# A change to a kernel

A Trainium2 kernel in Tile. Each change is traced through the code before it is run; then its result is given, and at the end why.

## The inputs

From the reference program:

~~~python
D_MODEL = 1024
BATCH = 1
SEQ = 1024
DEPTH = 2
DEC_BATCH = 1
DEC_SEQ = 32
PAST_LEN = 256
CHUNK = 64
N_MIXERS = 2
N_SGU_LAYERS = (DEPTH + 1) // 2
N_POOL_LAYERS = DEPTH // 2
D_SGU = 2 * D_MODEL
SGU_GROUPS = 8
SGU_GROUP_DIM = D_SGU // SGU_GROUPS
SGU_LEN = 128
POOL_WINDOWS = (2, 4, 8, 16)
POOL_GROUPS = len(POOL_WINDOWS)
POOL_GROUP_DIM = D_MODEL // POOL_GROUPS
POOL_MAX_W = max(POOL_WINDOWS)
POOL_STATE = POOL_MAX_W - 1
D_FF = 4 * D_MODEL
N_MOD = 6
EPS = 1e-6
kernel_name = "hybrid_sgu_pool_stream_encoder_step"
_drawn_inputs = setup_inputs
def setup_inputs(seed: int = 0) -> dict:
    key = jax.random.key(seed)
    ks = jax.random.split(key, 20)
    f32 = jnp.float32
    nrm = lambda k, shape, s=1.0: (jax.random.normal(k, shape, f32) * s)
    return {
        "x_prompt": nrm(ks[0], (BATCH, SEQ, D_MODEL)),
        "x_sample": nrm(ks[1], (DEC_BATCH, DEC_SEQ, D_MODEL)),
        "cache_pool": nrm(ks[2], (N_POOL_LAYERS, DEC_BATCH, POOL_STATE, D_MODEL)),
        "c_prompt": nrm(ks[3], (BATCH, D_MODEL)),
        "c_sample": nrm(ks[4], (DEC_BATCH, D_MODEL)),
        "g_norm": 1.0 + nrm(ks[5], (DEPTH, 4, D_MODEL), 0.05),
        "w_ada": nrm(ks[6], (DEPTH, D_MODEL, N_MOD * D_MODEL), 0.5 * D_MODEL ** -0.5),
        "b_ada": nrm(ks[7], (DEPTH, N_MOD * D_MODEL), 0.02),
        "sgu_w_in": nrm(ks[8], (N_SGU_LAYERS, D_MODEL, 2 * D_SGU), D_MODEL ** -0.5),
        "sgu_g_v": 1.0 + nrm(ks[9], (N_SGU_LAYERS, D_SGU), 0.05),
        "sgu_w_s": nrm(ks[10], (N_SGU_LAYERS, SGU_GROUPS, SGU_LEN, SGU_LEN), SGU_LEN ** -0.5),
        "sgu_b_s": 1.0 + nrm(ks[11], (N_SGU_LAYERS, SGU_GROUPS, SGU_LEN), 0.1),
        "sgu_w_out": nrm(ks[12], (N_SGU_LAYERS, D_SGU, D_MODEL), D_SGU ** -0.5),
        "pool_w_grp": nrm(ks[13], (N_POOL_LAYERS, POOL_GROUPS, POOL_GROUP_DIM, POOL_GROUP_DIM), POOL_GROUP_DIM ** -0.5),
        "pool_scale": 1.0 + nrm(ks[14], (N_POOL_LAYERS, D_MODEL), 0.1),
        "ffn_w_up": nrm(ks[15], (DEPTH, D_MODEL, D_FF), D_MODEL ** -0.5),
        "ffn_w_down": nrm(ks[16], (DEPTH, D_FF, D_MODEL), D_FF ** -0.5),
    }
def setup_inputs(seed=0):
    import zlib
    import numpy as np
    out = dict(_drawn_inputs(seed))
    spreads = {}
    factors = {}
    for name, (base, spread) in spreads.items():
        noise = np.random.default_rng([zlib.crc32(name.encode()), seed]).standard_normal(out[name].shape)
        drawn = base * np.exp(spread * noise) if base else spread * noise
        out[name] = __import__('jax').numpy.asarray(drawn.astype(out[name].dtype))
    for name, factor in factors.items():
        out[name] = (out[name] * factor).astype(out[name].dtype)
    return out
~~~

## The kernel

This version passes the check below. Parts that the changes do not touch are left out, as marked.

~~~python
from collections import deque
from contextlib import ExitStack
import concourse.bass as bass
import concourse.tile as tile
from concourse import mybir
from concourse.masks import make_identity
from concourse._compat import with_exitstack
F32 = mybir.dt.float32
F32R = mybir.dt.float32r
AF = mybir.ActivationFunctionType
ALU = mybir.AluOpType
AX = mybir.AxisListType
P = 128
D = 1024
KB = D // P
# ... lines 16 to 20 left out
HALO = 16
NV = 2
TILES = [(0, 384, 0), (384, 384, 0), (768, 256, DEC)]
NT = len(TILES)
# ... lines 25 to 39 left out
    b_ada,
    sgu_w_in,
    sgu_g_v,
    sgu_w_s,
    sgu_b_s,
    sgu_w_out,
    pool_w_grp,
    pool_scale,
    ffn_w_up,
    ffn_w_down,
    y_prompt,
    y_sample,
    state_pool_prompt,
    state_sgu_sample,
    state_pool_sample,
):
    nc = tc.nc
    act = nc.scalar.activation
    mm = nc.tensor.matmul
    time = {"pe": 0.0, "dve": 0.0}
    def tick(us):
        time["pe"] += us
        time["dve"] = max(time["dve"], time["pe"] - 4.0)
    def on_dve(op, fixed, rate):
        def run(out, *args, **kw):
            n = 1
            for k in out.shape[1:]:
                n *= k
            time["dve"] += fixed + n / rate
            return op(out, *args, **kw)
        return run
    tt = on_dve(nc.vector.tensor_tensor, 0.07, 950.0)
    stt = on_dve(nc.vector.scalar_tensor_tensor, 0.13, 950.0)
    ts = on_dve(nc.vector.tensor_scalar, 0.13, 1900.0)
    turn32 = on_dve(nc.vector.transpose, 0.06, 880.0)
    def pool(name, **kw):
        return ctx.enter_context(tc.tile_pool(name=name, bufs=1, reuse_waits="tile", **kw))
    const = pool("const")
    work = pool("work")
    psum = pool("psum", space=bass.MemoryType.PSUM)
    dram = pool("dram", space=bass.MemoryType.DRAM)
    ncol = [p + s for _, p, s in TILES]
    segs = [
        [(0, p, 0)] + ([(p, s, 1)] if s else []) for _, p, s in TILES
    ]
    hh = [None] * NT
    hl = [None] * NT
    def acc_tile(t):
        where = const if t < NT - 1 else work
        kw = {} if t < NT - 1 else {"tag": "acc", "bufs": 1}
        return where.tile([P, KB, HALO + ncol[t]], F32, name=f"acc{t}", **kw)
# ... lines 91 to 96 stand in the diff
    make_identity(nc, ident)
    onesr = const.tile([P, P], F32R, name="ones")
    ones = onesr.bitcast(F32)
    quad = const.tile([P, 32], F32, name="quad")
    nc.vector.tensor_reduce(
        out=quad, in_=ident.rearrange("p (c m) -> p m c", m=32), op=ALU.add, axis=AX.X
    )
    part = const.tile([P, 4, NV, 8], F32, name="part")
    inv = const.tile([P, 32], F32, name="inv")
    epsT = const.tile([P, 1], F32, name="eps")
    nc.vector.memset(epsT, EPS * D / P)
    for i in range(16):
        nc.vector.memset(inv[:, i : i + 1], 1.0 / (i + 1))
    def A(t, kb, c0=0, w=None):
        w = ncol[t] - c0 if w is None else w
        return acc[t][:, kb, HALO + c0 : HALO + c0 + w]
    def room(part, t, name, dtype=F32):
        return work.tile([P, KB, ncol[t]], dtype, tag=f"h{part}{t}", bufs=1, name=name)
    def ps_up(name):
        return psum.tile([P, 512], F32, tag="pu", bufs=2, name=name)
    def ps_dn(name):
        return psum.tile([P, 512], F32, tag="pd", bufs=3, name=name)
    def ps_ms(name):
        return psum.tile([P, 512], F32, tag="pm", bufs=3, name=name)
    def t_m(name):
        return work.tile([P, 384], F32, tag="m", bufs=3, name=name)
    def t_c(name):
        return work.tile([P, 384], F32, tag="c", bufs=3, name=name)
    def t_hid(kind, name, dtype=F32R):
        return work.tile([P, 384], dtype, tag="h" + kind, bufs=5, name=name)
    def t_st(name):
        return work.tile([P, 4], F32, tag="st", bufs=6, name=name)
    junk1 = t_st("junk")[:, 0:1]
    def t_x(name, shape):
        return work.tile(shape, F32, tag="x3", bufs=3, name=name)
    def t_raw(name):
        return work.tile([P, 1024], F32, tag="raw", bufs=RAW_SLOTS, name=name)
    one = t_hid("h", "one", F32)
    nc.vector.memset(one[:, :P], 1.0)
    nc.vector.tensor_copy(onesr, one[:, :P])
    rows = [
        [(g_norm.rearrange("l f (k p) -> (l f k) p", p=P), 64)],
        [(b_ada.rearrange("l (k p) -> (l k) p", p=P), 96)],
        [
            (c_prompt.rearrange("o (k p) -> (o k) p", p=P), 8),
            (c_sample.rearrange("o (k p) -> (o k) p", p=P), 8),
            (pool_scale.rearrange("o (k p) -> (o k) p", p=P), 8),
            (sgu_g_v.rearrange("o (k p) -> (o k) p", p=P), 16),
        ],
    ]
    vec_rows = [t_hid("l", f"row{i}", F32) for i in range(3)]
# ... lines 148 to 151 left out
    def load_vectors(queue, i, part):
        at = sum(k for _, k in rows[i][: part.start])
        for ap, k in rows[i][part]:
            queue.dma_start(vec_rows[i][at : at + k, :P], ap)
            at += k
    csil = const.tile([P, KB, NV], F32, name="csil")
    csil32 = work.tile([P, NV, 256], F32, tag="aa", bufs=2, name="csil32").rearrange(
        "p v (k m) -> p (v k) m", m=32
    )[:, 0:KB, :]
# ... lines 161 to 164 left out
        raw = vec_rows[2]
# ... lines 166 to 171 left out
        for raw, v in zip(vec_rows, vecs):
# ... lines 173 to 193 left out
    def add_ada(l, j):
        sl, q = j // 2, j % 2
        ada_last[(l, sl)] = len(stream)
        stream.append(
            (
                "ada",
# ... lines 200 to 206 left out
    ada_last = {}
    slots = deque(range(LENT - W_SLOTS, LENT))
    slots.rotate(LENT + 4)
    lent = {"left": LENT, "called": False}
    held = {}
# ... lines 212 to 225 left out
    def w_free(key):
        for i in held.pop(key):
            if i >= 0 and lent["called"]:
                lent["left"] -= 1
            else:
                slots.append(i)
    def w_call():
        lent["called"] = True
        for i in [i for i in slots if i >= 0]:
            slots.remove(i)
            lent["left"] -= 1
    def w_back():
        assert not lent["left"]
        lent.update(left=LENT, called=False)
        ring.clear()
        slots.extend(range(LENT))
    def add_wide(l, j):
        sl, q = j // 4, j % 4
        ada_last[(l, 2 * sl)] = ada_last[(l, 2 * sl + 1)] = len(stream)
# ... lines 245 to 254 left out
    def add_x(b):
        if b < 8:
            ap = x_prompt[0, b * P : (b + 1) * P, :]
        else:
            ap = x_sample[0]
        stream.append(("x", b, ap, None))
    def v_item(p, q):
        return (
            ("v", p, q),
            sgu_w_in[0][q * 256 : (q + 1) * 256, SGU + p * 512 : SGU + (p + 1) * 512].rearrange(
                "(k p) f -> p k f", p=P
            ),
            (2, 512),
        )
    def w_vpiece(p):
        for q in range(4):
            add_w(*v_item(p, q))
    def w_groups(n):
        gs, _ = mixes[n]
        for g in gs:
            for k in range(2):
                f = 2 * g + k
                add_w(
                    ("u", n, g, k),
                    sgu_w_in[0][:, f * P : (f + 1) * P].rearrange("(k p) f -> p k f", p=P),
                    (8, P),
                )
        for q in range(2):
            for g in gs:
                add_w(
                    ("o", n, g, q),
                    sgu_w_out[0][g * 256 : (g + 1) * 256, q * 512 : (q + 1) * 512].rearrange(
                        "(k p) d -> p k d", p=P
                    ),
                    (2, 512),
                )
    def w_upair(p):
        for j in range(4):
            f = 4 * p + j
            add_w(
                ("up", ("u", p), j),
                sgu_w_in[0][:, f * P : (f + 1) * P].rearrange("(k p) f -> p k f", p=P),
                (8, P),
                ("one", "two")[j % 2],
            )
        for q in range(4):
            add_w(
                ("dn", ("u", p), q),
                sgu_w_out[0][p * 512 : (p + 1) * 512, q * 256 : (q + 1) * 256].rearrange(
                    "(j p) d -> p j d", p=P
                ),
                (4, 256),
# ... lines 307 to 317 stand in the diff
                ("up", n, j),
                ffn_w_up[l][:, f * P : (f + 1) * P].rearrange("(k p) f -> p k f", p=P),
                (8, P),
                ("one", "two")[j % 2] if tiles == PAIR else "w",
            )
            if j % 2 == 1:
                one_ada()
        w = 256 // m
        for q in range(4 * m):
            add_w(
                ("dn", n, q),
                ffn_w_down[l][c * 512 : (c + m) * 512, q * w : (q + 1) * w].rearrange(
                    "(j p) d -> p j d", p=P
                ),
                (4 * m, w),
                "seven" if tiles == PAIR and (l, c) in SEVEN else "w",
            )
            one_ada()
    every = list(range(NT))
    PAIR = every[:2]
    passes = [(0, 0, [0], 1), (0, 0, [1], 1)]
    passes += [(0, c, PAIR, 1) for c in range(1, 8)]
    passes += [(0, c, [NT - 1], 2) for c in (0, 2, 4, 6)]
    passes += [(1, 0, [0], 1), (1, 0, [1], 1)]
    passes += [(1, c, PAIR, 1) for c in range(1, 8)]
# ... lines 343 to 349 stand in the diff
            add, l, j = rest.pop(0)
            add(l, j)
    for b in range(3):
        add_x(b)
    for q in range(4):
        for j in (8 + 2 * q, 9 + 2 * q, 2 * q, 2 * q + 1):
            add_ada(0, j)
        add_w(*v_item(0, q))
        if q == 0:
            for b in range(3, 6):
                add_x(b)
    first_ada = len(stream)
    for q in range(4):
        add_w(*v_item(1, q))
        if q < 3:
            add_x(6 + q)
    rest += [(add_ada, 0, j) for j in range(16, 40)] + [(add_wide, 0, j) for j in range(40, 48)]
    some_ada(8)
    for p in range(2, 4):
        w_vpiece(p)
        some_ada(8)
    rest += [(add_wide, 1, j) for j in (*range(8, 16), *range(8), *range(16, 48))]
    mixes = [((4, 5), every[:1]), ((6, 7), every[:1]), ((0, 1), every[2:]), ((2, 3), every[2:])]
    mixes += [((4, 5), every[1:]), ((6, 7), every[1:])]
    for n in range(len(mixes)):
        w_groups(n)
        if n == 1:
            for p in UPAIRS:
                w_upair(p)
                some_ada(3)
        if n > 3:
# ... lines 381 to 389 stand in the diff
    worder = [s[1] for s in stream if s[0] in ("w", "one", "two", "seven")]
    wpos = {k: i for i, k in enumerate(worder)}
    for _, key, _, _ in [s for s in stream if s[0] == "two"]:
        for x in ("A1", "A22", "S31", "S24"):
            wpos[("up", key[1], key[2] // 2, x)] = wpos[key]
    for _, key, _, _ in [s for s in stream if s[0] == "seven"]:
        for x in ("A1", "A22", "S31", "S24"):
            wpos[(*key, x)] = wpos[key]
    raws = {}
    loads = {}
    landed = {}
    LANDING = 5.0
    last_copy = [None]
    def behind_copy():
        return ExitStack() if last_copy[0] is None else tc.issue_after(last_copy[0])
    state = {"kept": 0, "issued": 0, "next": 0, "raw": 0, "used": 0, "folds": 0}
    deferred = []
    def in_raw(k):
        kind, key = stream[k][:2]
        return kind != "x" and not (kind == "ada" and k < first_ada)
    x_rows = [
        room("h", t, f"x_rows{t}")
        .rearrange("p k n -> p (k n)")
        .rearrange("p (b k n) -> p b k n", k=KB, n=P if t < NT - 1 else 32)
        for t in range(NT)
    ]
    junk = room("l", NT - 1, "xsq")
    def issue():
        while state["issued"] < len(stream):
            k = state["issued"]
            kind, key, ap, shape = stream[k]
            if in_raw(k):
                if state["raw"] == RAW_SLOTS:
                    return
                state["raw"] += 1
                r = t_raw(f"raw{k}")
            elif kind == "x":
                r = x_rows[min(key // 3, NT - 1)]
                r = r[:, key % 3] if key < 6 else r
            else:
                r = w_tile(f"raw{k}")
            if kind == "x" and key < 6:
                i = nc.sync.dma_start(r, ap.rearrange("t (k n) -> t k n", n=P))
            elif kind == "x":
                for j in range(ap.shape[0] // 32):
                    for a in range(4):
                        i = nc.sync.dma_start(
                            r[32 * a : 32 * a + 32, 4 * (key - 6) + j],
                            ap[32 * j : 32 * j + 32].rearrange("s (k a m) -> s a k m", a=4, m=32)[:, a],
                        )
            else:
                i = nc.sync.dma_start(r.rearrange("p (a b) -> p a b", a=shape[0]), ap)
# ... lines 442 to 444 left out
            state["issued"] += 1
# ... lines 446 to 458 left out
    def quads(n, j, r1, r2):
# ... lines 460 to 463 left out
        def second():
# ... lines 465 to 467 left out
            for at, x in ((512, a21), (0, a11)):
                w = slice(at, at + 512)
# ... lines 470 to 472 left out
        def third():
# ... lines 474 to 476 left out
            state["raw"] -= 1
        def fourth():
            w_split(key("A22"), a22, 512)
            state["raw"] -= 1
        subs.extend([(2, first), (2, second), (2, third), (1, fourth)])
    def sevens(key, r):
# ... lines 483 to 502 left out
        def fourth():
            parts("A22", a22, 256)
            state["raw"] -= 1
# ... lines 506 to 533 left out
        slot = {1: (0, 0), 2: (1, 1), 4: (2, 2), 5: (3, 3)}.get(which)
# ... lines 535 to 546 left out
    def do_ada_pe(l, sl, q, r):
        if q == 0:
            ada_acc[0] = ps_ms(f"ada{l}_{sl}")
# ... lines 550 to 581 left out
                work.tile([P, 512], F32, tag="aa", bufs=2, name=f"aa{l}_{sl}_{w}_{i}")
# ... lines 583 to 585 left out
        aa = ada_acc[0]
# ... lines 587 to 599 left out
    def turn_sums(l, sl, r, w, aa):
        ns = w // 256
        i = sl * ns % 4
        if i == 0 and state["folds"]:
# ... lines 604 to 616 left out
        state["folds"] = 1
        def fold():
            state["folds"] = 0
            pa = ps_ms(f"ada{l}_{sl}")
# ... lines 621 to 634 left out
    def defer(step, us=None):
        at = 0.0 if us is None else max(time["pe"], time["dve"]) + us
        deferred.append((at, step))
    def run_deferred(force=False):
        n = len(deferred)
        while n > 0 and (force or deferred[0][0] <= time["pe"]):
# ... lines 641 to 644 left out
    def x_turn(b, r):
        t = b // 3
        c0 = (b - 3 * t) * P
        for half in range(2):
# ... lines 649 to 652 left out
            dst = acc[t][:, half * 4 : half * 4 + 4, HALO + c0 : HALO + c0 + P]
# ... lines 654 to 667 left out
    def stream_ready():
        k = state["next"]
        if k >= len(stream):
            return False
        if subs:
            return len(slots) - state["kept"] >= subs[0][0]
        return len(slots) - state["kept"] >= {"w": 2, "one": 2, "two": 2, "seven": 1}.get(stream[k][0], 0)
    def stream_step():
        if not subs and stream[state["next"]][0] == "one":
            issue()
            state["next"] += 1
        k = state["next"]
# ... lines 680 to 682 left out
        if kind in ("two", "seven"):
# ... lines 684 to 688 left out
            if not subs:
                state["next"] += 1
# ... lines 691 to 704 left out
        elif kind == "ada":
# ... lines 706 to 712 left out
        state["next"] += 1
        if in_raw(k):
            state["raw"] -= 1
        issue()
    def stream_waits():
        kind, key = stream[state["next"]][:2]
        main = kind in ("w", "one", "two", "seven")
        near = main and wpos[key] <= state["used"] + 2
        if last_copy[0] is not None and not near and time["pe"] < landed.get(state["next"], 1e9):
            return True
        if main:
            return bool(fillers) and wpos[key] > state["used"] + 5 and time["dve"] > time["pe"] + 1.0
        return kind in ("ada", "wide") and time["dve"] > time["pe"] + 0.5
    def need_w(key):
        state["used"] = max(state["used"], wpos[key])
        while key not in witem:
# ... lines 729 to 731 left out
    def need_ada(l, which):
        k = max(ada_last[(l, which * 4 + i)] for i in range(4))
        while state["next"] <= k:
# ... lines 735 to 743 left out
    def pull(force=False):
# ... lines 745 to 751 left out
        else:
            f = next((f for f in list(fillers)[:2] if open_(f)), None)
            if f is None:
                return False
        try:
            step = next(f[1])
# ... lines 758 to 765 left out
    def weave(streams=1):
        if streams:
            n = 0
            run_deferred()
            while n < streams and stream_ready() and not stream_waits():
                turn = bool(subs) and stream[state["next"]][0] == "wide"
                stream_step()
                n += not turn
        while time["dve"] < time["pe"] - slack[0] and fillers:
            if not pull():
                break
    def finish(tag):
        while any(f[0] == tag for f in fillers):
# ... lines 779 to 801 left out
    class Stat:
        def __init__(self, t, tag, split=True, small=False):
            self.t, self.tag, self.n, self.split, self.small = t, tag, ncol[t], split, small
            self.todo = []
        def square_small(self, k, src):
# ... lines 807 to 817 left out
            if k + w == KB:
# ... lines 819 to 822 left out
        def add_small(self):
            while self.todo:
# ... lines 825 to 834 left out
        def square(self, k, src=None):
# ... lines 836 to 865 left out
            if k + w == KB and self.split:
# ... lines 867 to 887 left out
    def residual(st, l, cf, tag, out, store=True, stat=True, loads=None, r=None, small=False):
        t = st.t
        n = ncol[t]
        xos = {}
        def load(k2):
            xos[k2] = t_x(f"xo_{tag}_{k2}", [P, 2, n])
            i = nc.sync.dma_start(xos[k2], xd[t][:, 2 * k2 : 2 * k2 + 2, :])
            if loads is not None:
                loads.append(i.ins)
        if r is None:
            got = []
            yield from st.finish(got)
            r = got[0]
        st2 = Stat(t, tag + "x", small=small)
        for half in range(2):
            for k2 in (2 * half, 2 * half + 1):
                load(k2)
            for k2 in (2 * half, 2 * half + 1):
# ... lines 906 to 917 left out
                a = acc[t][:, 2 * k2 : 2 * k2 + 2, HALO:]
# ... lines 919 to 922 left out
        if store:
            nc.sync.dma_start(xd[t], acc[t][:, :, HALO:])
        out.append(st2)
    def modulate(st, l, cf, sh, keep=False):
        t = st.t
        got = []
        yield from st.finish(got)
        yield from apply(t, l, cf, sh, got[0])
    def apply(t, l, cf, sh, r, keep=False):
        hh[t] = room("h", t, f"hh{l}_{cf}_{t}", F32R)
        hl[t] = room("l", t, f"hl{l}_{cf}_{t}", F32R)
        parts = [[(k, *seg) for seg in segs[t]] for k in range(KB)]
        if keep and len(segs[t]) == 1:
            parts = [parts[k] + parts[k + 1] for k in range(0, KB, 2)]
        for part in parts:
            xs = []
            for k, c0, w, v in part:
                x = A(t, k, c0, w)
                a = t_m(f"mt{t}_{k}_{v}")[:, :w] if keep else x
                stt(
                    out=a,
                    in0=x,
                    scalar=coef[:, l, cf, v, k : k + 1],
                    in1=r[:, c0 : c0 + w],
                    op0=ALU.mult,
                    op1=ALU.mult,
                )
                xs.append(a)
            if keep:
                yield False
            for i, (a, (k, c0, w, v)) in enumerate(zip(xs, part)):
                if keep and i > 0:
                    yield False
                b = mod[:, l, sh * 8 + k, v : v + 1]
                act(out=hh[t][:, k, c0 : c0 + w], in_=a, func=AF.Identity, bias=b, scale=1.0)
            for a, (k, c0, w, v) in zip(xs, part):
                stt(
                    out=hl[t][:, k, c0 : c0 + w],
                    in0=a,
                    scalar=mod[:, l, sh * 8 + k, v : v + 1],
                    in1=hh[t][:, k, c0 : c0 + w].bitcast(F32),
                    op0=ALU.add,
                    op1=ALU.subtract,
                )
            yield False
    def first_norm(t):
        n = ncol[t]
        nb = 3
        cp = t_c(f"r_h0_{t}")
        got = []
        yield from spread(t, ssx[:, 3 * t : 3 * t + nb], f"h0_{t}", got, cp)
        act(out=cp[:, :n], in_=got[0][:, :n], func=AF.Copy)
        yield "statistics"
        yield from apply(t, 0, 0, 0, cp, keep=True)
    def last_first_norm(t):
        for j in range(ncol[t] // 32):
            turn32(acc[t][:, :, HALO + 32 * j : HALO + 32 * j + 32], x_rows[t][:, j])
        yield False
        st = Stat(t, f"h0_{t}")
        for k in range(KB):
            st.square(k)
        yield False
        got = []
        yield from st.finish(got)
        yield "statistics"
        yield from apply(t, 0, 0, 0, got[0], keep=True)
    def products(ps, n, terms, of=None):
# ... lines 990 to 996 left out
    def v_mm(ps, p, b, ks):
# ... lines 998 to 1001 left out
        for k in ks:
            wh, wl = need_w(("v", p, k // 2))
            o = (k % 2) * 512
            if b == 8:
# ... lines 1006 to 1008 left out
                mm(ps[: 2 * m, :], a, wl[:, o : o + 512], start=False, stop=k == KB - 1)
# ... lines 1010 to 1014 left out
            a_l = hl[t][:, k, c0 : c0 + m]
            mm(ps[:m, :], a_h, wh[:, o : o + 512], start=k == 0, stop=False)
            mm(ps[:m, :], a_h, wl[:, o : o + 512], start=False, stop=False)
            mm(ps[:m, :], a_l, wh[:, o : o + 512], start=False, stop=k == KB - 1)
# ... lines 1019 to 1029 left out
    def statistics(h):
        while next(h) != "statistics":
            pass
    def stream_to(kind, key):
        k = max(i for i, s in enumerate(stream) if s[0] == kind and s[1] == key)
        while state["next"] <= k:
# ... lines 1036 to 1040 left out
    def early_mm(bs, q):
        wh, wl = witem[("v", 0, q)]
        for second in (False, True):
            for k, b in [(k, b) for k in range(2) for b in bs] if q == 0 else [
                (k, b) for b in bs for k in range(2)
            ]:
# ... lines 1047 to 1049 left out
                a_h, a_l = hh[t][:, kb, c0 : c0 + P], hl[t][:, kb, c0 : c0 + P]
                w = slice(k * 512, k * 512 + 512)
                for a in (a_h,) if second else (a_h, a_l):
                    mm(
# ... lines 1054 to 1057 left out
                        stop=kb == KB - 1 and second,
# ... lines 1059 to 1062 left out
    def conditions(q):
        stream_to("ada", (0, 4 + q, 1))
        stream_to("ada", (0, q, 1))
# ... lines 1066 to 1071 left out
    def row(h):
        next(h)
        next(h)
    with tc.manual_schedule():
# ... lines 1076 to 1085 left out
        next(h0)
        next(h0)
        stream_to("ada", (0, 4, 0))
        turn_vectors()
        stream_to("ada", (0, 4, 1))
        next(h0)
        statistics(h0)
        fold()
        next(h0)
        stream_to("ada", (0, 0, 1))
        fold()
        stream_to("w", ("v", 0, 0))
        next(h0)
        late_hi.pop()()
        next(h0)
# ... lines 1101 to 1103 left out
        next(h1)
        turn()
        next(h1)
        stream_to("ada", (0, 5, 1))
        turn()
        fold()
        next(h1)
# ... lines 1111 to 1113 left out
        next(h1)
        row(h1)
        stream_to("ada", (0, 1, 1))
        next(h0)
# ... lines 1118 to 1120 left out
        for q in range(1, 4):
# ... lines 1122 to 1124 left out
            next(h1)
# ... lines 1126 to 1129 left out
            if q < 3:
                conditions(q + 1)
                fold()
                next(h0)
# ... lines 1134 to 1139 left out
        v_mm(ps, 0, 5, range(KB))
# ... lines 1141 to 1155 left out
        for _ in range(3):
# ... lines 1157 to 1160 left out
    def last_normed():
        next(h2)
        yield
        next(h2)
# ... lines 1165 to 1167 left out
        for _ in h2:
            pass
        yield
        for half in range(2):
# ... lines 1172 to 1175 left out
            nc.vector.tensor_copy(x[:, :, 0:DEC], hh[NT - 1][:, ks, 256 : 256 + DEC])
            nc.vector.tensor_copy(x[:, :, DEC:], hl[NT - 1][:, ks, 256 : 256 + DEC])
            hs.append(x)
    HK = KB // 2
    combo = {}
    u_open = []
    def u_sums():
        while lent["left"] or "acc" not in u_open:
# ... lines 1184 to 1186 left out
        x = work.tile([P, 3, 2, 384], F32R, tag="acc", bufs=1, name="combo_acc")
        units += [(x[:, i, 0], x[:, i, 1]) for i in range(3)]
        def both(t, k):
            return hh[t][:, k, :].bitcast(F32), hl[t][:, k, :].bitcast(F32)
# ... lines 1191 to 1195 left out
        combo[1] = [(hh[0][:, k], hl[0][:, k]) for k in range(HK)]
        for k in range(HK):
            while k == HK - 1 and "hs" not in u_open:
# ... lines 1199 to 1218 left out
        while "h0" not in u_open:
# ... lines 1220 to 1232 left out
    for p, b in v_order:
        ps = ps_dn(f"pv{p}_{b}")
        v_mm(ps, p, b, range(KB))
        v_end(ps, p, b)
        next(h2_steps, None)
        if p == 2 and b < NT:
            with tc.issue_after(loads[("v", 2, 3)]):
                nc.sync.dma_start(xd[b], acc[b][:, :, HALO:])
        if p == 2 and b == NT - 1:
            u_open.append("acc")
# ... lines 1243 to 1265 left out
    fillers.append(("state", sgu_state()))
    fold_lag[0] = 0.3
    pending = []
    def flush():
        while pending:
# ... lines 1271 to 1274 left out
    def accumulate(t, d, ps, first):
        n = ncol[t]
# ... lines 1277 to 1280 left out
    def up_terms(wkey, t):
        wh, wl = need_w(wkey)
        return [
            (wh[:, k * P : (k + 1) * P], wl[:, k * P : (k + 1) * P], hh[t][:, k, :], hl[t][:, k, :])
            for k in range(KB)
# ... lines 1286 to 1301 left out
    def gating(t, mix, put):
        n = ncol[t]
# ... lines 1304 to 1317 left out
        def factors(g):
            wt, _, turn = mix[g]
            while turn:
# ... lines 1321 to 1376 left out
    def sgu_item(p, t, mix, after):
        gs, tiles = mixes[p]
        last = t == tiles[-1]
        n = ncol[t]
# ... lines 1381 to 1399 left out
        def down():
            for d in range(KB):
# ... lines 1402 to 1419 left out
        for j in range(4):
# ... lines 1421 to 1423 left out
            weave(2 if len(tiles) == 1 else 1)
# ... lines 1425 to 1430 left out
    def take_hid(name, many):
        if not many:
            more_hid[:] = [None, 0]
        else:
            i = more_hid[1]
            more_hid[1] += 1
            if i % 10 >= 5:
                if more_hid[0] is None:
                    assert not lent["left"]
# ... lines 1440 to 1442 left out
    def ffn_item(p, t, after):
        l, c, tiles, m = passes[p]
        last = t == tiles[-1]
        n = ncol[t]
# ... lines 1447 to 1458 left out
        def down():
            for d in range(KB):
# ... lines 1461 to 1469 left out
                if d == 0 and after is not None:
                    st = Stat(t, f"rf{l}_{t}", l == 0 or t < NT - 1)
                if after is not None:
                    st.square(d)
                    if l == 1 and t == NT - 1:
# ... lines 1475 to 1485 left out
        for j in range(4 * m):
            up(j)
            weave()
            if j == 0:
                flush()
                if far_hid:
                    far_hid.clear()
                    acc[NT - 1] = acc_tile(NT - 1)
                if tiles == [1] and c == 0:
                    singles.append(l)
                    fillers.appendleft(("combos", combos()))
                if l == 1 and c + m == 8 and last and t == NT - 1:
# ... lines 1498 to 1502 left out
    def pair_item(p, after, ends, gate=None):
        l, c, tiles, _ = passes[p] if gate is None else ("u", p[1], PAIR, 1)
        n = ncol[0]
        hid = {t: [None] * 4 for t in tiles}
        seven = gate is None and (l, c) in SEVEN
        blocks = {x: [] for x in ("B11", "B21", "B22", "T1", "T2", "T3", "T4")}
        raw = {}
# ... lines 1510 to 1524 left out
                    work.tile([P, 512], F32R, tag="aa", bufs=2, name=f"fa{j}{name}")[:, :n] for j in range(2)
# ... lines 1526 to 1577 left out
        def parts(x):
# ... lines 1579 to 1581 left out
            return [(hh[t][:, k0 + k, :], hl[t][:, k0 + k, :]) for k in range(HK)]
        def quad_product(ps, jp, w, x, first):
            key, at = w
            wh, wl = need_w(("up", p, jp, key))
            tick(12 * (0.004 + n / 2265.0))
            for k, (rh, rl) in enumerate(parts(x)):
                o = slice(at + k * P, at + (k + 1) * P)
# ... lines 1589 to 1601 left out
        def up(jp):
# ... lines 1603 to 1614 left out
            if jp == 0:
                flush()
                finish("combos" if gate is None else "usums")
                if state["kept"]:
                    state["kept"] = 0
# ... lines 1620 to 1624 left out
            while late_puts:
# ... lines 1626 to 1661 left out
        def down():
            sts = {}
            for q in range(4):
                wh, wl = need_w(("dn", p, q))
                for t in tiles:
                    two = [(d, ps_dn(f"pg{l}_{c}_{t}_{d}")) for d in (2 * q, 2 * q + 1)]
                    wait = (3 if gate is None else 2) if q == 0 and t == tiles[-1] else 4
# ... lines 1669 to 1671 left out
                    for d, ps in two:
# ... lines 1673 to 1679 left out
                        if d % 2 == 1 and t == tiles[-1]:
# ... lines 1681 to 1684 left out
        def down_seven():
            banks = {}
            PLAN = {
# ... lines 1688 to 1700 left out
            def product(q, i, js=(0, 1)):
                x, w, at, b = PLAN[i]
# ... lines 1703 to 1706 left out
                for jp in js:
                    rh, rl = blocks[b][jp]
                    o = slice(at + jp * P * (1 if w == "A22" else 2), at + jp * P * (1 if w == "A22" else 2) + P)
# ... lines 1710 to 1763 left out
            def squares(t):
                st = Stat(t, f"rf{l}_{t}")
                for d in range(KB):
# ... lines 1767 to 1775 left out
        if seven and not far_hid:
            finish(f"ffn{l}_{NT - 1}")
            x = work.tile([P, 3, 2, 384], F32R, tag="acc", bufs=1, name="far")
# ... lines 1779 to 1785 left out
        if passes[p + 1][2] != PAIR:
            slack[0] = 0.0
            finish(f"ffn{l}_{NT - 1}")
            fillers.append(late_norm.pop())
# ... lines 1790 to 1796 left out
        for i, (c0, r0, nr) in enumerate(LAST):
            for r in range(r0, r0 + nr, 32):
                nc.sync.dma_start(
                    last_ps["raw"][r : r + 32, i].rearrange("p (j m) -> p j m", m=32),
                    xtd[:, :, :, c0 + r : c0 + r + 32].rearrange("s a k m -> s (a k) m"),
                )
    def turn_x(i):
        if i == 0:
            last_ps["x"] = rows_last("h", "xlast")
        _, r0, nr = LAST[i]
        turn32(
            last_ps["x"][r0 : r0 + nr, i].rearrange("p (k a s) -> p a k s", k=KB, a=4),
            last_ps["raw"][r0 : r0 + nr, i].rearrange("p (a k m) -> p a k m", a=4, k=KB),
        )
    def scale_last(d):
        t = NT - 1
        for c0, w, v in segs[t]:
            a = A(t, d, c0, w)
            act(out=a, in_=a, func=AF.Copy, scale=coef[:, 1, 3, v, d : d + 1])
    def turn_last(d):
        half = d // 4
        for i, (c0, _, _) in enumerate(LAST):
            if d % 4 == 0:
                take = ps_up if half == 0 and i < 2 else (ps_ms if half == 0 or i < 2 else ps_dn)
                last_ps[(i, half)] = take(f"yT{i}_{half}")
            nc.tensor.transpose(
                last_ps[(i, half)][:, (d % 4) * P : (d % 4 + 1) * P], A(NT - 1, d, c0, P), ident
            )
    def mix_to_ffn(st, l):
        t = st.t
        out = []
        need_ada(l, 2)
        last = t == NT - 1
        r = []
        if l == 0 and last:
            yield from st.finish(r)
            while not combined:
                yield 1.0
        yield from residual(
            st,
            l,
            1,
            f"r1_{l}_{t}",
            out,
            store=l == 0 or not last,
            r=r[0] if r else None,
            small=last,
        )
        if l == 1 and last:
            for a in range(4):
                nc.sync.dma_start(xtd[:, a], acc[t][32 * a : 32 * a + 32, :, HALO:])
        need_ada(l, 4)
# ... lines 1849 to 1857 stand in the diff
                    stt(
                        out=a,
                        in0=a,
                        scalar=coef[:, l, 2, v, k : k + 1],
                        in1=got[0][:, c0 : c0 + w],
                        op0=ALU.mult,
# ... lines 1864 to 1877 stand in the diff
                b = mod[:, l, 3 * 8 + k, v : v + 1]
                act(out=h, in_=a.bitcast(F32), func=AF.Identity, bias=b, scale=1.0)
                stt(out=a, in0=a.bitcast(F32), scalar=b, in1=h.bitcast(F32), op0=ALU.add, op1=ALU.subtract)
            yield False
    late_norm = []
    singles = []
    combined = []
    def both(t, k):
        return hh[t][:, k : k + 2, :].bitcast(F32), hl[t][:, k : k + 2, :].bitcast(F32)
    def t_two(name):
        return t_x(name, [P, 768]).rearrange("p (k n) -> p k n", k=2)
    def keep_parts(x, out):
        for i, (h, l) in enumerate(out):
            act(out=h, in_=x[:, i, :], func=AF.Copy)
            tt(out=l, in0=x[:, i, :], in1=h.bitcast(F32), op=ALU.subtract)
    def combos():
        while lent["left"] or not singles:
            yield 1.0
        singles.clear()
        units = []
        for tag, n in (("R", 8), ("hh2", 3), ("hl2", 3)):
            x = work.tile([P, n, 2, 384], F32R, tag=tag, bufs=1, name=f"combo_{tag}")
            units += [(x[:, i, 0], x[:, i, 1]) for i in range(n)]
        spare_hid[:] = [units.pop(0) for _ in range(2)]
        for i in (2, 3, 4):
            combo[i] = units[4 * i - 8 : 4 * i - 4]
        combo[1] = [(hh[0][:, k], hl[0][:, k]) for k in range(HK)]
        for k in (0, 2):
            x, y, z = (t_two(f"combo_{v}{k}") for v in "xyz")
            tt(out=x, in0=both(0, k)[0], in1=both(0, k)[1], op=ALU.add)
            tt(out=y, in0=both(0, HK + k)[0], in1=both(0, HK + k)[1], op=ALU.add)
            yield True
            tt(out=z, in0=y, in1=x, op=ALU.subtract)
            keep_parts(z, combo[3][k : k + 2])
            yield True
            tt(out=z, in0=both(1, k)[0], in1=both(1, k)[1], op=ALU.add)
            tt(out=x, in0=x, in1=z, op=ALU.subtract)
            keep_parts(x, combo[1][k : k + 2])
            yield True
            tt(out=y, in0=y, in1=x, op=ALU.subtract)
            keep_parts(y, combo[2][k : k + 2])
            yield True
            tt(out=z, in0=both(1, HK + k)[0], in1=both(1, HK + k)[1], op=ALU.add)
            tt(out=z, in0=z, in1=y, op=ALU.subtract)
            keep_parts(z, combo[4][k : k + 2])
            yield False
        combined.append(1)
    def to_ffn0(st):
        fillers.append((f"ffn0_{st.t}", mix_to_ffn(st, 0)))
    def upair_item(p):
        gs = (2 * p, 2 * p + 1)
# ... lines 1929 to 1955 left out
    def upairs():
        u_open.append("h0")
        need_w(("up", ("u", UPAIRS[0]), 0, "A1"))
        state["kept"] = 2
# ... lines 1960 to 1965 left out
        acc[NT - 1] = acc_tile(NT - 1)
    for p, (gs, tiles) in enumerate(mixes):
# ... lines 1968 to 1970 left out
        for t in tiles:
# ... lines 1972 to 1974 left out
    late = pool("late")
    pool_ext = {}
    def to_pool(st):
        t = st.t
        n = ncol[t]
        npr, nsm = TILES[t][1], TILES[t][2]
        def run():
# ... lines 1982 to 1984 left out
            small = t == NT - 1
            if small:
                yield from st.finish(r)
                while len(combined) < 2:
# ... lines 1989 to 1991 left out
            got = []
            yield from out[0].finish(got)
            r = got[0]
            if nsm:
                ext = t_m("ext")
                pool_ext["e"] = ext.rearrange("p (k c) -> p k c", k=KB)
# ... lines 1998 to 2012 left out
            for k in range(KB):
# ... lines 2014 to 2032 left out
            if t == 0:
                nc.vector.memset(acc[0][:, :, 0:HALO], 0.0)
            if t + 1 < NT:
                nc.vector.tensor_copy(acc[t + 1][:, :, 0:HALO], acc[t][:, :, n : n + HALO])
            yield 0.5 if t == NT - 1 else False
            if t == NT - 1:
                for src, out_ap, nm in (
                    (acc[t][:, :, HALO + npr - 32 : HALO + npr], state_pool_prompt[0, 0], "p"),
                    (pool_ext["e"][:, :, 16:48], state_pool_sample[0, 0], "s"),
                ):
                    so = t_x(f"stp_{nm}", [P, 256]).rearrange("p (k s) -> p k s", k=KB)
                    turn32(so, src)
                    for a in range(4):
                        nc.sync.dma_start(
                            out_ap.rearrange("t (k a s) -> a t k s", k=KB, a=4)[a],
# ... lines 2048 to 2050 left out
            parts = [(acc[t][:, :, 0 : HALO + npr], npr, 0, "p")]
            if nsm:
                parts.append((pool_ext["e"], nsm, npr, "s"))
            for src, w, dst0, nm in parts:
                for g in range(4):
# ... lines 2056 to 2058 left out
                    for lev in range(g + 1):
                        nxt = t_x(f"win{t}{nm}{g}_{lev}", [P, 2, HALO + w])
                        lo += step
                        tt(
                            out=nxt[:, :, lo:],
                            in0=cur[:, :, lo:],
                            in1=cur[:, :, lo - step : HALO + w - step],
# ... lines 2066 to 2070 left out
                    body = cur[:, :, HALO:]
                    hsrc = src[:, 2 * g : 2 * g + 2, HALO:]
                    dst = acc[t][:, 2 * g : 2 * g + 2, HALO + dst0 : HALO + dst0 + w]
                    win = WINDOWS[g]
                    first = t == 0
                    if first:
                        tt(
                            out=cur[:, :, HALO : HALO + win],
                            in0=cur[:, :, HALO : HALO + win],
# ... lines 2080 to 2082 left out
                        tt(
                            out=dst[:, :, 0:win],
                            in0=cur[:, :, HALO : HALO + win],
# ... lines 2086 to 2104 left out
                    wgs[g] = late.tile([P, 2, 256], F32, tag="wg", bufs=1, name=f"wg{t}_{g}")
# ... lines 2106 to 2130 left out
    def run_ffn(l, after):
        for p, (pl, c, tiles, m) in enumerate(passes):
            if pl != l:
                continue
            ends = [t for t in tiles if not any(q[0] == l and t in q[2] for q in passes[p + 1 :])]
            if tiles == PAIR:
                pair_item(p, after, ends)
                continue
            for t in tiles:
                if c == 0:
                    if any(f[0] == f"ffn{l}_{t}" for f in fillers) and not far_hid:
                        flush()
                    finish(f"ffn{l}_{t}")
# ... lines 2144 to 2146 left out
    def turn_out(t):
        y_sq[t] = room("hl"[t], 1, f"y_sq{t}").rearrange("p k n -> p (k n)")
        for i in range(TILES[t][1] // 32):
            turn32(
                y_sq[t][:, 256 * i : 256 * i + 256].rearrange("p (k s) -> p k s", k=KB),
                acc[t][:, :, HALO + 32 * i : HALO + 32 * i + 32],
            )
            yield i % 2 == 0
    def store_out(t, queue, ks):
        col0, npr, _ = TILES[t]
        y = y_prompt[0, col0 : col0 + npr, :].rearrange("(i m) c -> m i c", m=32)
        for k in ks:
            for a in range(4):
                x = y_sq[t][32 * a : 32 * a + 32].rearrange("p (i k s) -> p i k s", k=KB, s=32)
# ... lines 2161 to 2163 left out
    def to_out(st):
# ... lines 2165 to 2169 left out
        if nsm:
            blocks.append((npr, nsm, y_sample[0]))
        def last():
            turn_last(KB - 2)
            pn = ps_dn("pn_last")
            nb = len(LAST)
            for k in (0, KB - 1):
                if k > 0:
                    turn_last(KB - 1)
                for i, (c0, _, _) in enumerate(LAST):
                    mm(
                        pn[:, 2 * i : 2 * i + 2],
                        st.sq[:, k, c0 : c0 + P],
                        ones[:, 0:2],
                        start=k == 0 and i == 0,
                        stop=k > 0 and i == nb - 1,
                        skip_group_check=True,
                    )
            sums = pn[:, : 2 * nb].rearrange("p (b c) -> p b c", c=2)[:, :, 0]
            r, q = (t_st(f"{x}_last")[:, :nb] for x in ("r", "q"))
            act(out=r, in_=sums, func=AF.Abs_reciprocal_sqrt, scale=1.0 / D)
            tt(out=q, in0=r, in1=r, op=ALU.mult)
            stt(out=q, in0=sums, scalar=-0.5 / D, in1=q, op0=ALU.mult, op1=ALU.mult)
            stt(out=r, in0=q, scalar=1.5, in1=r, op0=ALU.add, op1=ALU.mult)
            xt = last_ps["x"]
            dsts = [dst for _, _, dst in blocks]
            for i, (_, r0, nr) in enumerate(LAST):
                rows = slice(r0, r0 + nr)
                for half in range(2):
                    d = slice(half * 512, half * 512 + 512)
                    y, x = last_ps[(i, half)][rows, :], xt[rows, i, d]
                    if nr == P:
                        stt(out=x, in0=y, scalar=r[rows, i : i + 1], in1=x, op0=ALU.mult, op1=ALU.add)
                        nc.sync.dma_start(dsts[i][:, d], x)
                        continue
                    z = t_x(f"zlast{half}", [P, 512])[rows, :]
                    if half == 0:
                        act(out=z, in_=y, func=AF.Copy, scale=r[rows, i : i + 1])
                        nc.gpsimd.tensor_tensor(out=x, in0=z, in1=x, op=ALU.add)
                    else:
                        w = slice(0, 320)
                        act(out=z[:, w], in_=y[:, w], func=AF.Copy, scale=r[rows, i : i + 1])
                        nc.gpsimd.tensor_tensor(out=x[:, w], in0=z[:, w], in1=x[:, w], op=ALU.add)
                        w = slice(320, 512)
                        stt(
                            out=x[:, w],
                            in0=y[:, w],
                            scalar=r[rows, i : i + 1],
                            in1=x[:, w],
                            op0=ALU.mult,
                            op1=ALU.add,
                        )
# ... lines 2222 to 2227 stand in the diff
                return
            loads = []
            yield from residual(st, 1, 3, f"r2_1_{t}", [], store=False, stat=False, loads=loads)
            if t == 1:
                yield from store_out(0, nc.sync, range(4, KB))
            yield from turn_out(t)
            if t == 0:
                yield from store_out(0, nc.gpsimd, range(4))
            else:
                yield from store_out(1, nc.sync, range(6))
                yield from store_out(1, nc.gpsimd, range(6, KB))
        fillers.append((f"out_{t}", run()))
    run_ffn(1, to_out)
    flush()
    for t in PAIR:
        finish(f"squares_{t}")
    for t in range(NT):
        finish(f"out_{t}")
_INS = [
    "x_prompt", "x_sample", "cache_pool", "c_prompt", "c_sample", "g_norm", "w_ada", "b_ada",
    "sgu_w_in", "sgu_g_v", "sgu_w_s", "sgu_b_s", "sgu_w_out", "pool_w_grp", "pool_scale",
    "ffn_w_up", "ffn_w_down",
]
_OUTS = [
    ((1, SEQ, D), "float32"),
    ((1, DEC, D), "float32"),
    ((1, 1, 15, D), "float32"),
    ((1, 1, DEC, SGU), "float32"),
    ((1, 1, 15, D), "float32"),
]
def kernel(**inputs):
    import numpy as _np
    import concourse.bacc as _bacc
    import concourse.tile as _tile
    from concourse import mybir as _mybir
    from concourse.bass_utils import run_bass_kernel_spmd as _run
    nc = _bacc.Bacc(
        "TRN2", target_bir_lowering=False, num_devices=1, dynamic_dma_scratch_size=1024
    )
    arrays, args = {}, []
    for name in _INS:
        a = _np.ascontiguousarray(inputs[name])
        arrays[f"in_{name}_dram"] = a
        args.append(
            nc.dram_tensor(
                f"in_{name}_dram", a.shape, _mybir.dt.from_np(a.dtype), kind="ExternalInput"
            ).ap()
        )
    for i, (shape, dtype) in enumerate(_OUTS):
        dt = _mybir.dt.from_np(_np.dtype(dtype))
        args.append(nc.dram_tensor(f"out_{i}_dram", shape, dt, kind="ExternalOutput").ap())
# ... lines 2279 to 2282 left out
~~~

## The check

Each version is built for the chip and then run in the instruction-level simulator with its race detector on. The run must end, and the outputs must be finite and agree with the reference within bounds. A version can fail by a data race, a semaphore race, a deadlock, NaN or inf, wrong values, a read of memory that it has not written, or a refusal by the build. The simulator fills memory that was never written with NaN and refuses most reads of bytes that still belong to an earlier tile. Tile gives a tile its slot at its first write; tiles of one tag take their slots in the order in which the code first writes them, while other ready work may be reordered; a deadlock over slots is found when the kernel is built.

## Change 1, to the kernel above

~~~diff
--- before.py
+++ after.py
@@ -91,6 +91,7 @@
     acc = [acc_tile(t) for t in range(NT)]
     xd = [dram.tile([P, KB, n], F32, name=f"xd{t}") for t, n in enumerate(ncol)]
     vd = dram.tile([SEQ + DEC, SGU], F32, name="vd")
+    scaled = dram.tile([P, KB, ncol[-1]], F32, name="scaled")
     LAST = [(0, 0, P), (P, 0, P), (ncol[-1] - P, P - DEC, DEC)]
     xtd = dram.tile([32, 4, KB, ncol[-1]], F32, name="xtd")
     ident = const.tile([P, P], F32, name="ident")
@@ -307,11 +308,11 @@
             )
     def w_chunk(n, ada=0):
         l, c, tiles, m = passes[n]
-        left = [ada]
+        at = [0]
         def one_ada():
-            if left[0] > 0:
-                left[0] -= 1
-                some_ada(1)
+            i, calls = at[0], 6 * m
+            at[0] += 1
+            some_ada((i + 1) * ada // calls - i * ada // calls)
         for j in range(4 * m):
             f = 4 * c + j
             add_w(
@@ -343,7 +344,7 @@
     passes += [(1, c, [NT - 1], 2) for c in (0, 2, 4, 6)]
     LEND_AT = (("v", 1, 3), ("up", 0, 0))
     UPAIRS = (0, 1)
-    SEVEN = ((1, 4), (1, 5), (1, 6), (1, 7))
+    SEVEN = ((0, 5), (0, 6), (1, 4), (1, 5), (1, 6), (1, 7))
     rest = []
     def some_ada(n):
         for _ in range(min(n, len(rest))):
@@ -381,9 +382,9 @@
             some_ada(5)
     for n, (l, c, tiles, m) in enumerate(passes):
         if tiles == PAIR:
-            w_chunk(n, (1 if c < 3 else 2) if l else (5 if c == 1 else 6) if c < 7 else 1)
+            w_chunk(n, 0 if l else {1: 5, 2: 7, 3: 8, 4: 8, 5: 0, 6: 0, 7: 4}[c])
             continue
-        w_chunk(n)
+        w_chunk(n, 8 if l and c == 0 and tiles == [NT - 1] else 0)
         if l == 0 and tiles != [NT - 1] and c > 0:
             some_ada(c + 1 if tiles == [1] else 2)
     some_ada(99)
@@ -1849,9 +1850,6 @@
         if last:
             got = []
             yield from out[0].finish(got)
-            if l == 0:
-                late_norm.append((f"ffn{l}_{t}", apply(t, l, 2, 3, got[0])))
-                return
             for k in range(KB):
                 for c0, w, v in segs[t]:
                     a = A(t, k, c0, w)
@@ -1864,14 +1862,14 @@
                         op1=ALU.mult,
                     )
                 yield False
-            nc.sync.dma_start(xd[t], acc[t][:, :, HALO:])
+            nc.sync.dma_start(scaled, acc[t][:, :, HALO:])
             late_norm.append((f"ffn{l}_{t}", shift(t, l)))
             return
         yield from modulate(out[0], l, 2, 3)
     def shift(t, l):
         hh[t] = room("h", t, f"hh{l}_2_{t}", F32R)
         hl[t] = room("l", t, f"hl{l}_2_{t}", F32R)
-        nc.sync.dma_start(hl[t].bitcast(F32), xd[t])
+        nc.sync.dma_start(hl[t].bitcast(F32), scaled)
         for k in range(KB):
             for c0, w, v in segs[t]:
                 a, h = hl[t][:, k, c0 : c0 + w], hh[t][:, k, c0 : c0 + w]
@@ -2222,6 +2220,8 @@
                     nc.sync.dma_start(dsts[i][:, d], x)
             yield False
         def run():
+            while state["next"] <= max(ada_last[(1, 20 + i)] for i in range(4)):
+                yield 1.0
             need_ada(1, 5)
             if t == NT - 1:
                 yield from last()
~~~

### Trace

1. Hunks in order.
 - (a) New DRAM tile `scaled`, [128, 8, 288] F32.
 - (b) `w_chunk` spreads `ada` conditioning items over `6 * m` calls.
 - (c) `SEVEN` gains (0,5) and (0,6). These passes take the "seven" stream kind, `down_seven`, and the `far` tile of tag "acc".
 - (d) New conditioning counts per pass: layer 0 pairs, none in layer 1 pairs, 8 for the layer 1 pass (c=0, tile 2).
 - (e) The layer 0 early return with `apply` is removed.
 - (f) The store goes to `scaled` instead of `xd[t]`.
 - (g) `shift` loads from `scaled`.
 - (h) `to_out`'s `run` yields until the layer 1 items 20 to 23 have streamed.

2. Hunk (b): are there exactly 6m calls? The up loop has 4m trips and calls on odd j, giving 2m. The down loop calls 4m times. With m=1 and ada=7 the increments are 7·1//6=1, 14//6-1=1, 21//6-2=1, 28//6-3=1, 35//6-4=1, 42//6-5=2, in all 7. With m=2 and ada=8 there are 12 calls, and the last gives 8-7=1. The sums telescope to `ada`. With 0 nothing is issued.

3. Hunk (d): is every item placed, and early enough? `rest` first holds 24+8=32 and three `some_ada(8)` leave 8. The 48 layer 1 wides make 56. The `UPAIRS` loop takes 2·3, leaving 50, and n=4 and n=5 take 5 each, leaving 40. In the pass loop a PAIR pass does `continue`, and `some_ada(c + 1 ...)` needs `c > 0` on single tiles, which never holds. Layer 0 takes 5+7+8+8+0+0+4=32. The remaining 8 go to layer 1 c=0 of tile 2. The sum is exactly 40, and `some_ada(99)` finds nothing left.

4. Which items come late? The 40 are j=0..7 and 16..47 of layer 1. Those taken through c=4 number 28, ending at j=35; c=7 takes j=36..39; the last eight are j=40..47. `add_wide` sets sl=j//4, so j=40..47 fill `ada_last[(1, 20..23)]`, which is `need_ada(1, 5)`. The entries 16..19, `need_ada(1, 4)`, finish with j=39 in layer 0. `mix_to_ffn` of layer 1 comes after that.

5. Tag "aa" has two slots, shared by wide sums and by the `fa{j}{name}` tiles of the pair item. Could a half-finished wide sum hold a slot when `fa` is written? A sum runs over q=0..3. Before c=5, 28 items are in, seven whole groups of four, and they precede c=5's weights in the stream, which `need_w` takes in order. During c=5 and c=6 no wide is scheduled. The c=7 wides come at calls 1, 2, 4 and 5, the first after all four up weights of c=7. Running ahead into c=6 would need free slots for those weights. The slot count and the `fa` condition are in left-out lines, so this stays an open risk without a printed failure.

6. Hunk (c): does `far` displace live data in tag "acc", bufs=1? At c=5, `if seven and not far_hid` first does `finish(f"ffn{l}_{NT - 1}")`. For l=0 that generator runs `residual(..., store=l == 0 or not last, ...)`, which writes `xd[2]`. It then scales `acc[2]` in place and stores it with `nc.sync.dma_start(scaled, acc[t][:, :, HALO:])`. Afterwards `acc[2]` holds nothing that is not also in DRAM. `far` is 3·2·384·4=9216 bytes against 8·304·4=9728 for `acc`, so it fits. Its first write waits on the readers of `acc[2]`.

7. Does `finish` at c=5 stall? The last-tile path has `while not combined: yield 1.0`. `combos` appends to `combined`, and every pair item's first `up` does `finish("combos")`, so this was done by c=1. `need_ada(l, 2)` and `need_ada(l, 4)` of layer 0 cover items streamed long before.

8. Which `acc[2]` do later writers use? The first `ffn_item` after the pairs is (0, 0, [2]). At j=0 it runs `flush()`, then `far_hid.clear()` and `acc[NT - 1] = acc_tile(NT - 1)`. At c=6 `not far_hid` is false, so one `far` serves both. At c=7 the pass is not seven and allocates no second one. The down products of tile 2 come after j=0, so they name the new tile.

9. The halo differs between layers: in layer 0 `to_pool(1)` copies `acc[1]`'s tail into `acc[2][:, :, 0:HALO]`. Could that be traced before the new `acc_tile`, writing an old tile under `far`? `to_pool(1)` follows the statistics of tile 1 after c=7 and must first pass its residual, several steps. Only `list(fillers)[:2]` are considered, and `to_pool(0)` is in line. Between the pair and the new tile stand the completion of `shift`, one `up(0)` and one `weave()`. The copy lands after the new tile on that path, though the exact pull rule is left out.

10. Hunks (e) to (g): does splitting `apply` into scale, store and `shift` keep the values? `apply` with keep=False computed x·coef·r in place, then hh = a + b and hl = (a+b) - hh. The loop in `mix_to_ffn` does the same product with `coef[:, l, 2, v, ...]`, and `shift` uses `mod[:, l, 3 * 8 + k, ...]`, the same sh=3. The shapes of `scaled` and `hl[t]` agree at [128, 8, 288].

11. Why a new buffer? In layer 0 `xd[2]` must survive for `to_pool`'s residual, which loads `xd[t]`. Storing scaled values there would corrupt it, and the diff avoids that. In layer 1 `scaled` is rewritten after its layer 0 read, a DRAM tile dependency that Tile tracks. The DMA page of the Trainium skill says that only a completion wait orders two DMAs on the same bytes; both go through the tile `scaled`, so that wait is generated. The layer 1 output for tile 2 uses `xtd`, so `xd[2]` is not needed there.

12. `shift` writes rooms "hh2" and "hl2", which hold combos 2 to 4 of the pair. The removed `apply` took the same rooms at the same point, the `late_norm.pop()` of c=7. The new access is a sync DMA as first writer instead of ScalarE, and it waits for the PE readers of the combos. Layer 1 already had this form. No cycle is printed.

13. Hunk (h): can the new loop spin for ever? The wides end with the c=0 chunk of tile 2. The weights of c=2, 4 and 6 follow, and `need_w` for them drives `state["next"]` past the wides. The `finish(f"out_{t}")` calls come after `run_ffn(1, to_out)`, by which time the condition is false. `finish("ffn1_2")` needs only `shift`, queued earlier. `scale_last` reads `coef[:, 1, 3]` in the last pass, c=6, after both out fillers have had c=2 and c=4 to call `need_ada(1, 5)`; whether that coefficient is forced otherwise, the printed lines do not show.

14. Weighing: the counts close exactly, groups of four end before the seven passes of layer 0, and both DRAM buffers keep their contents. The riskiest new access is `far` over `acc[2]` in layer 0, closed by the `scaled` store and by `acc[NT - 1] = acc_tile(NT - 1)`. What remains is a slot deadlock over "aa", or a halo write to the old tile. The forecast is a pass.

Verdict before the run: it passes the check (chance of passing: 73 in 100).

### Result

The version passed the check.

## Why change 1 passed

A near version deadlocked:

~~~text
DeadlockException: Deadlock detected!
Tile wg0_3_12737 (needed by I-12738, InstDMACopy from kernel.py::2104) is waiting for a slot of tag 'wg' of pool 'late' (bufs=1); all of that tag's slots are held by wg0_1_12493.
Tile hl0_2_2_11208 (needed by I-11209, InstDMACopy from kernel.py::1872) is waiting for a slot of tag 'hl2' of pool 'work' (bufs=1); all of that tag's slots are held by combo_hl2_6893.
Tile fa00_5_T1_1_9916 (needed by I-9918, InstActivation from kernel.py::1274) is waiting for a slot of tag 'aa' of pool 'work' (bufs=2); all of that tag's slots are held by aa1_8_512_0_9410, aa1_8_512_1_9411.
[cut]
~~~

From that version to this one:

~~~diff
--- before.py
+++ after.py
@@ -383,5 +383,5 @@
     for n, (l, c, tiles, m) in enumerate(passes):
         if tiles == PAIR:
-            w_chunk(n, 0 if l else {1: 5, 2: 6, 3: 8, 4: 8, 5: 0, 6: 0, 7: 5}[c])
+            w_chunk(n, 0 if l else {1: 5, 2: 7, 3: 8, 4: 8, 5: 0, 6: 0, 7: 4}[c])
             continue
         w_chunk(n, 8 if l and c == 0 and tiles == [NT - 1] else 0)
~~~

Passes (0,5) and (0,6) joined `SEVEN`, and their pair item takes `fa` tiles from tag "aa" with `bufs=2`. The wide conditioning sums, named `aa{l}_{sl}_{w}_{i}`, use the same two slots. `add_wide` sets `sl, q = j // 4, j % 4`, so one sum takes four stream items.

What keeps this right is the counts passed to `w_chunk`. The 40 items left before the passes are j=0..7 and 16..47 of layer 1. Through c=4 the passing version takes 5+7+8+8=28, seven whole groups ending at j=35. Passes 5 and 6 take 0, and c=7 takes j=36..39.

The near version has 6 for c=2 and 5 for c=7. That makes 27 items before c=5, ending at j=34, so j=35, the last part of sum `sl=8`, is streamed with c=7. The message shows this: `aa1_8_512_0_9410` and `aa1_8_512_1_9411` hold both "aa" slots, and `fa00_5_T1_1_9916` of pass 5 waits. The sum's end, j=35, lies in the stream behind every weight of passes 5 and 6 and the four up weights of c=7, and the message shows that it was not reached while pass 5 waited. The waits on 'hl2' and 'wg' are likely consequences. The rule, that a tile waits until a slot of its tag is free, is the message's; the group of four comes from the code.

On a chip. No chip run of this version is shown, and a pass in the simulator leaves that open.

The trace in hindsight. The forecast was right. Step 5 decided it, with step 4's count: seven whole groups before c=5 and no wide in passes 5 and 6. The near version's 27 shows that this count carries the result.

Step 3 is false in "needs `c > 0` on single tiles, which never holds": (0,2), (0,4) and (0,6) of the last tile have c > 0; `tiles != [NT - 1]` excludes them. Step 7 is false in "every pair item's first `up`": with a gate it finishes "usums". Step 12 is false in "which hold combos 2 to 4": after two units are popped, combo 2 lies wholly in "R"; "hh2" and "hl2" hold parts of combos 3 and 4. Step 12 is also false in "instead of ScalarE": the sync DMA writes `hl[t]`, which `apply` first wrote with `stt` on VectorE, while `hh[t]` is still first written by ScalarE.

Steps 5, 9 and 13 left doubts on left-out lines; the pass settles them for this version, the slot deadlock of step 5 already at the build.

To carry over. When a change gives one pass tiles of a tag that multi-part sums also hold, count the stream items before that pass and check that they end on a whole group, with the rest scheduled after the pass.
